# A change to a kernel

A Trainium2 kernel in raw Bass. Each change is traced through the code before it is run; then its result is given, and at the end why.

## The inputs

From the reference program:

~~~python
D_MODEL = 1024
BATCH = 1
SEQ = 128
DEPTH = 1
DEC_BATCH = 1
DEC_SEQ = 512
PAST_LEN = 256
GRID_W = 64
D_ATTN = D_MODEL // 2
HEAD_DIM = 64
N_HEADS_A = D_ATTN // HEAD_DIM
WIN_ROWS = 8
WIN_COLS = 16
D_POOL = D_MODEL // 4
POOL_WINDOWS = (2, 4, 8, 16)
POOL_GROUP_DIM = D_POOL // len(POOL_WINDOWS)
D_CONV = D_MODEL // 4
CONV_WIDTH = 31
D_MIX = D_ATTN + D_POOL + D_CONV
D_IN = 3 * D_ATTN + D_POOL + 2 * D_CONV
N_EXPERTS = 16
N_GROUPS = 4
EXPERTS_PER_GROUP = N_EXPERTS // N_GROUPS
TOP_K = 2
D_FF = 512
EPS = 1e-6
kernel_name = "hybrid_natten_pool_conformer_moe_diffusion_step"
_drawn_inputs = setup_inputs
def setup_inputs(seed: int = 0) -> dict:
    key = jax.random.key(seed)
    ks = jax.random.split(key, 32)
    def nrm(k, shape, s):
        return jax.random.normal(k, shape, jnp.float32) * s
    return {
        "x_prompt": nrm(ks[0], (BATCH, SEQ, D_MODEL), 1.0),
        "x_sample": nrm(ks[1], (DEC_BATCH, DEC_SEQ, D_MODEL), 1.0),
        "cache_k": nrm(ks[2], (DEC_BATCH, DEPTH, PAST_LEN, N_HEADS_A, HEAD_DIM), 1.0),
        "cache_v": nrm(ks[3], (DEC_BATCH, DEPTH, PAST_LEN, N_HEADS_A, HEAD_DIM), 1.0),
        "c": nrm(ks[4], (DEC_BATCH, D_MODEL), 1.0),
        "c_ctx": nrm(ks[5], (D_MODEL,), 1.0),
        "w_ada": nrm(ks[6], (DEPTH, D_MODEL, 6 * D_MODEL), 0.5 * D_MODEL ** -0.5),
        "b_ada": nrm(ks[7], (DEPTH, 6 * D_MODEL), 0.02),
        "norm1_g": 1.0 + nrm(ks[8], (DEPTH, D_MODEL), 0.1),
        "norm2_g": 1.0 + nrm(ks[9], (DEPTH, D_MODEL), 0.1),
        "w_in": nrm(ks[10], (DEPTH, D_MODEL, D_IN), D_MODEL ** -0.5),
        "w_out": nrm(ks[11], (DEPTH, D_MIX, D_MODEL), D_MIX ** -0.5),
        "rpb": nrm(ks[12], (DEPTH, N_HEADS_A, 2 * WIN_ROWS - 1, 2 * WIN_COLS - 1), 0.1),
        "pool_w": nrm(ks[13], (DEPTH, len(POOL_WINDOWS), POOL_GROUP_DIM, POOL_GROUP_DIM), POOL_GROUP_DIM ** -0.5),
        "pool_scale": 1.0 + nrm(ks[14], (DEPTH, D_POOL), 0.1),
        "conv_w": nrm(ks[15], (DEPTH, CONV_WIDTH, D_CONV), CONV_WIDTH ** -0.5),
        "conv_b": nrm(ks[16], (DEPTH, D_CONV), 0.02),
        "conv_ln_g": 1.0 + nrm(ks[17], (DEPTH, D_CONV), 0.1),
        "conv_ln_b": nrm(ks[18], (DEPTH, D_CONV), 0.02),
        "conv_pw_w": nrm(ks[19], (DEPTH, D_CONV, D_CONV), D_CONV ** -0.5),
        "conv_pw_b": nrm(ks[20], (DEPTH, D_CONV), 0.02),
        "w_router": nrm(ks[21], (D_MODEL, N_EXPERTS), D_MODEL ** -0.5),
        "b_router": nrm(ks[22], (N_EXPERTS,), 0.01),
        "moe_w_gate": nrm(ks[23], (DEPTH, N_EXPERTS, D_MODEL, D_FF), D_MODEL ** -0.5),
        "moe_w_up": nrm(ks[24], (DEPTH, N_EXPERTS, D_MODEL, D_FF), D_MODEL ** -0.5),
        "moe_w_down": nrm(ks[25], (DEPTH, N_EXPERTS, D_FF, D_MODEL), D_FF ** -0.5),
        "final_g": 1.0 + nrm(ks[26], (D_MODEL,), 0.1),
    }
def setup_inputs(seed=0):
    import zlib
    import numpy as np
    out = dict(_drawn_inputs(seed))
    spreads = {}
    factors = {'cache_k': 3.01,
     'rpb': 8.0,
     'pool_scale': 2.688,
     'conv_b': 6.061,
     'conv_ln_g': 2.879,
     'conv_ln_b': 6.258,
     'conv_pw_b': 8.0}
    for name, (base, spread) in spreads.items():
        noise = np.random.default_rng([zlib.crc32(name.encode()), seed]).standard_normal(out[name].shape)
        drawn = base * np.exp(spread * noise) if base else spread * noise
        out[name] = __import__('jax').numpy.asarray(drawn.astype(out[name].dtype))
    for name, factor in factors.items():
        out[name] = (out[name] * factor).astype(out[name].dtype)
    return out
~~~

## The kernel

This version passes the check below. Parts that the changes do not touch are left out, as marked.

~~~python
from contextlib import ExitStack
import numpy as np
import concourse.bass as bass
from concourse import mybir
from concourse.alu_op_type import AluOpType as ALU
ACT = mybir.ActivationFunctionType
F32 = mybir.dt.float32
U32 = mybir.dt.uint32
I32 = mybir.dt.int32
AX = mybir.AxisListType
P = 128
D = 1024
KD = D // P
NCTX = 128
NLAT = 512
NTOK = NLAT + NCTX
TT = NTOK // P
# ... lines 18 to 23 left out
NE, NG, EPG = 16, 4, 4
# ... lines 25 to 37 left out
EXTRA = 32
WIDE = 2
VISIT = [0, 1, 12, 2, 6, 7, 13, 3, 8, 9, 14, 4, 10, 11, 15, 5]
def held(c):
    return P if c > 96 else 96 if c > 64 else 64
def most_overflow():
    left, n = 2 * NTOK, 0
    for least in sorted(c + 1 + EXTRA * (p == WIDE) for p, c in enumerate(CAP)) + [P] * (2 * NTOK // P):
        if left < least:
            return n
        left, n = left - least, n + 1
MAXOV = most_overflow()
MAXOV += MAXOV % 2
NT = NE + MAXOV + 2
# ... lines 52 to 58 stand in the diff
CO, _o = {}, 0
for _n, _w in CW:
    CO[_n] = (_o, _o + _w)
    _o += _w
# ... lines 63 to 111 left out
def fill_plan(evacuation):
    plan = [(("vec",), "D")]
# ... lines 114 to 135 left out
    for i in range(1, TT + LAG):
        if 1 < i < TT:
            plan.append((("wo", i, 0), "D"))
        if i >= LAG:
            plan += [(("hT", i - LAG, 0), "A"), (("hT", i - LAG, 1), "A")]
        if i < TT:
            plan.append((("wo", i, 1), "D"))
        if i >= TT:
# ... lines 144 to 150 stand in the diff
STEPS = PAIRS + 3
BESIDE = {0: [("pw", 0)], 1: [("pw", 1)], 2: [("pwc",)], 3: [("ada", 9)], 4: [("adT", 9)], 15: [("modT",)],
          PAIRS + 1: [("Sc", 0), ("Sc", 1)], PAIRS + 2: [("wo", 0, 0)]}
PLAN = fill_plan(False)
TAKEN = fill_plan(True)
NTH = {key: n for n, (key, _) in enumerate(PLAN)}
# ... lines 157 to 176 left out
def build(nc, t):
    ctx = ExitStack()
    def sb(name, shape, dt=F32):
# ... lines 180 to 182 left out
    bank = [ctx.enter_context(nc.psum_tensor(f"bank{i}", [P, 512], F32)) for i in range(8)]
# ... lines 184 to 186 left out
    rb = sb("rb", [P, 16952])
    rc = sb("rc", [P, KD * NTOK])
    re = sb("re", [P, 5440])
# ... lines 190 to 193 left out
    adr = sb("adr", [P, P])
    mod = sb("mod", [P, 6, 2, KD])
# ... lines 196 to 203 left out
    wts = sb("wts", [P, 2, TT])
# ... lines 205 to 207 left out
    def K(name):
        return cst[:, CO[name][0]:CO[name][1]]
    def V(name):
        return (vecT if name in dict(VR) else cwT)[:, VO[name][0]:VO[name][0] + VO[name][1]]
    ident = K("ident")
    hT = ra[:, :].rearrange("p (k n) -> p k n", k=KD)
    bc = ra[:, 0:4096].rearrange("p (b n) -> p b n", b=4)
# ... lines 215 to 227 left out
    pts = cuts[11].rearrange("p (b n) -> p b n", b=2)
    hT0 = cuts[9].rearrange("p (k n) -> p k n", k=KD)
    ckr = cuts[10][:, 0:1024].rearrange("p (j n) -> p j n", j=2)
    odd = rb[:, 0:12288].rearrange("p (q n) -> p q n", q=3)
# ... lines 232 to 240 stand in the diff
    junk = re[:, 2048:3072]
    junk2 = ra[:, 4096:5120]
    e0, e1, e2, e3 = 2 * LC, 2 * LC + 2 * NTOK, 2 * LC + 2 * NTOK + 2 * NACC, 2 * LC + 4 * NTOK + 2 * NACC
    yc = re[:, 0:e0].rearrange("p (m n) -> p m n", m=2)
    sg = re[:, e0:e1].rearrange("p (m n) -> p m n", m=2)
    acc = re[:, e1:e2].rearrange("p (m n) -> p m n", m=2)
# ... lines 247 to 254 left out
    yo = re[:, 0:2048].rearrange("p (b n) -> p b n", b=2)
    gs = re[:, 2048:3072].rearrange("p (b n) -> p b n", b=2)
    hidT = re[:, 3072:4096].rearrange("p (b f n) -> p b f n", b=2, f=FC)
    wset = [[slots[:, s, :] for s in EVEN], [odd[:, q, :] for q in range(3)]]
    fy = slots[:, :, :].rearrange("p a b -> p (a b)")[:, 0:2 * TT * D].rearrange("p (c k n) -> p c k n", c=TT, k=2)
# ... lines 260 to 267 stand in the diff
    S = {n: sem(n) for n in """cst_in rest_in w3_in vec_in cw_in small_in poolw_in cachek_in cachev_in rpb_in rpad_out rwin_out raw_in bc_in bc2_in
        psum_full evac_a evac_d cond_zero cond_ready ssq_ready ms_ready sqrt_ready xn_ready mod_ready h_ready h0_ready
# ... lines 270 to 277 stand in the diff
    w_odd = [sem(f"w_odd{i}") for i in range(3)]
    x_in = [sem(f"x_in{i}") for i in range(TT)]
    h2_out = [sem(f"h2_out{i}") for i in range(2)]
    xg_in = [sem(f"xg_in{i}") for i in range(2)]
    y_out = [sem(f"y_out{i}") for i in range(2)]
    fy_in = [sem(f"fy_in{i}") for i in range(TT)]
    def chained(eng, name):
        n = [0]
        def link(ins):
            n[0] += 1
            ins.then_inc(S[name], 1)
            eng.wait_ge(S[name], n[0])
        return link
    def filled(eng, *key):
        eng.wait_ge(S["psum_full"], NTH[key] + 1)
        return bank[BANK[key]]
    def emptied(eng, *key):
        eng.wait_ge(S["evac_a" if WHO[key] == "A" else "evac_d"], TURN[key])
# ... lines 296 to 303 left out
    def ge(eng, s, n):
        if not (isinstance(n, int) and n <= 0):
            eng.wait_ge(S[s] if isinstance(s, str) else s, n)
# ... lines 307 to 320 left out
    def turn(i, b):
        return 2 * i + b if isinstance(i, int) else NE
    def place(n):
        return VISIT[n] if n < NE else n
# ... lines 325 to 336 left out
    def y_stored(i, b):
        if isinstance(i, int):
            return stored(b, 2 * i + b) + 16 * max(0, i - NE // 2)
        return i * 16 + (stored(b, NE) - 16 * (NE // 2))
    block = ctx.enter_context(nc.Block())
    @block.sync
    def _(sp):
        sp.dma_start(cst[:, 0:P], t["consts"][:, 0:P]).then_inc(S["cst_in"], 16)
        for n, (key, _) in enumerate(LOADS):
# ... lines 346 to 363 left out
            if kind == "ada":
                src = t["w_ada"][0].rearrange("(k p) n -> p k n", p=P)[:, :, 512 * j:512 * j + 512]
            elif kind == "in":
                src = t["w_in"][0].rearrange("(k p) n -> p k n", p=P)[:, :, 512 * j:min(512 * j + 512, 2304)]
            else:
                src = t["w_out"][0].rearrange("(k p) n -> p k n", p=P)[:, 4 * j:4 * j + 4, :]
            if n == 13:
# ... lines 371 to 374 left out
                for c in (96, 64):
                    at_q = [q for q in range(NE) if held(CAP[q]) == c]
                    rest = t["yd"][at_q[0] * P:(at_q[-1] + 1) * P, :].rearrange("(q p) n -> p q n", p=P)[c:P]
                    sp.dma_start(rest, cuts[11][0:P - c, :].unsqueeze(1).to_broadcast([P - c, len(at_q), D])).then_inc(
                        S["zeros_out"], 16)
            k, w = src.shape[1], src.shape[2]
            if key == ("in", 3):
                dst = slots[:, SLOT[n], :].rearrange("p (k n) -> p k n", k=KD)
                sp.dma_start(dst[:, 0:2], src[:, 0:2]).then_inc(S["w3_in"], 16)
                sp.dma_start(dst[:, 2:KD], src[:, 2:KD]).then_inc(w_slot[SLOT[n]], 16)
                continue
            sp.dma_start(slots[:, SLOT[n], 0:k * w].rearrange("p (k n) -> p k n", k=k), src).then_inc(w_slot[SLOT[n]], 16)
# ... lines 387 to 394 left out
        for q in range(3):
            sp.wait_ge(S["psum_full"], NTH[LOADS[NLOAD - 3 + q][1]] + 1)
            load(0, q, 0)
            if q == 0:
                emptied(sp, "aT", 4)
                load(1, 0, 1)
                for r in (1, 2):
                    src = t["w_ada"][0].rearrange("(k p) n -> p k n", p=P)[:, :, 512 * (9 + r):512 * (10 + r)]
                    sp.dma_start(odd[:, r, :].rearrange("p (k n) -> p k n", k=KD), src).then_inc(w_odd[r], 16)
        for r in (1, 2):
            sp.wait_ge(S["psum_full"], NTH["ada", 9 + r] + 1)
            if r == 2:
                for b in range(2):
# ... lines 408 to 415 stand in the diff
                if isinstance(tile, int) and tile == WTILE:
                    sp.wait_ge(S["more_y_evac"], 1)
                    for q in range(4):
                        sp.dma_start(t["yd"][MORE * P:MORE * P + EXTRA, 256 * q:256 * q + 256],
                                     yo2[32 * q:32 * q + 32, :]).then_inc(S["more_out"], 16)
                return
            row = place(tile) * P
            for h in range(2):
                sp.dma_start(t["yd"][row:row + 64, 512 * h:512 * h + 512],
                             yo[64 * h:64 * h + 64, b, 0:512]).then_inc(y_out[b], 16)
            if held(cap(tile)) == 96:
                for q in range(4):
                    sp.dma_start(t["yd"][row + 64:row + 96, 256 * q:256 * q + 256],
                                 yo[32 * q:32 * q + 32, b, 512:768]).then_inc(y_out[b], 16)
        for tile in range(NE - 2):
# ... lines 431 to 433 left out
            at_n = 1 + MAXOV + place(tile + 2) - 2
            e = sp.value_load(oi[0:1, at_n:at_n + 1], min_val=0, max_val=NE - 1)
            sp.wait_ge(S["gu_full"], tile * 4 + 2)
            load(b, 0, e)
            sp.wait_ge(S["gu_full"], tile * 4 + 4)
            load(b, 1, e)
            sp.wait_ge(S["y_full"], tile * 2 + 2)
# ... lines 441 to 443 left out
        def load_more(b, tile, n):
            at_n = slice(n + 1, n + 2) if isinstance(n, int) else bass.ds(n + 1, 1)
            e = sp.value_load(oi[0:1, at_n], min_val=0, max_val=NE - 1)
            sp.wait_ge(S["gu_full"], tile * 4 + 2)
            load(b, 0, e)
            sp.wait_ge(S["gu_full"], tile * 4 + 4)
            load(b, 1, e)
            sp.wait_ge(S["y_full"], tile * 2 + 2)
# ... lines 452 to 482 left out
    def _(act):
        link = chained(act, "act_chain")
        sc = nc.scalar
        def evac(out, in_, func=ACT.Copy, last=True, **kw):
            ins = sc.activation(out, in_, func, **kw)
            if last:
                ins.then_inc(S["evac_a"], 1)
        o = 0
        for name, rows in VR:
            src = t[name]
            if len(src.shape) == 2:
                src = src[0]
# ... lines 495 to 607 left out
        for m in range(2):
            evac(mT[:, 4 + m, NLAT:NTOK], b[:, m * P:(m + 1) * P], ACT.Identity, last=m == 1,
                 scale=V("pool_scale")[:, m:m + 1])
# ... lines 611 to 680 left out
        def xt_out(i, b):
            c = cap(turn(i, b))
            act.wait_ge(S["xt_full"], i * 4 + (2 * b + 1))
            ge(act, "gu_full", i * 8 + (4 * b - 4))
            sc.activation(xt[:, b, 0:4, 0:c], bank[0][:, :].rearrange("p (k n) -> p k n", k=4)[:, :, 0:c],
                          ACT.Copy).then_inc(S["xt_evac_a"], 1)
        def tiles(i, b):
            c = cap(turn(i, b))
            wide = turn(i, b) == WTILE
            n = c + EXTRA * wide
            ge(act, "hid_done", i * 4 + (2 * b - 2))
            for h in range(2):
                act.wait_ge(S["gu_full"], i * 8 + (4 * b + (2 if small(turn(i, b)) else h + 1)))
                if small(turn(i, b)):
                    sc.activation(gs[:, b, P * h:P * h + P], bank[2][:, P * h:P * h + P], ACT.Silu).then_inc(S["silu_done"], 1)
                    continue
                if wide:
                    sc.activation(gs2[:, 2 * h:2 * h + 2], halves(bank[2 + h], n)[:, :, P:n], ACT.Silu)
                sc.activation(halves(gs[:, b, 2 * c * h:], c), halves(bank[2 + h], n)[:, :, 0:c],
                              ACT.Silu).then_inc(S["silu_done"], 1)
            xt_out(i + b, 1 - b)
            if turn(i, b) == WTILE - 1:
# ... lines 703 to 711 stand in the diff
            if small(turn(i, b)):
                act.wait_ge(S["hidT_full"], smalls(turn(i, b)))
# ... lines 714 to 738 stand in the diff
    @block.vector
    def _(dve):
        link = chained(dve, "dve_chain")
        v = nc.vector
        def evac(out, in_):
            v.tensor_copy(out, in_).then_inc(S["evac_d"], 1)
# ... lines 745 to 753 left out
        def mean_of(i):
# ... lines 755 to 760 left out
            v.tensor_scalar(ss[:, 0, i:i + 1], ss[:, 0, i:i + 1], 1.0 / D, EPS, ALU.mult, ALU.add).then_inc(S["ms_ready"], 1)
# ... lines 762 to 827 left out
            emptied(dve, "S", 8 * tile + 7)
# ... lines 829 to 852 left out
        def add_mixed(i, hf):
# ... lines 854 to 856 left out
            cols = slice(512 * hf, 512 * hf + 512)
# ... lines 858 to 911 left out
        def beats(values, groups, out):
            w = 16 * groups
            mine = values.rearrange("p (g e) -> p g e", g=groups).unsqueeze(3).to_broadcast([P, groups, 4, 4])
# ... lines 915 to 949 left out
        ex, rk, ofs, jt, row, til, ov, tt_, sl = (q10[:, q] for q in range(9))
# ... lines 951 to 956 left out
        rank, rows = ranks[:, 0:n], ranks[:, n:]
# ... lines 958 to 963 left out
        v.tensor_tensor(firsthot, three(sel2[:, 0:n])[:, :, 0:2], K("tok").unsqueeze(2).to_broadcast([P, TT, 2]),
                        ALU.mult).then_inc(S["tiles_hot"], 1)
# ... lines 966 to 971 left out
        tab = room[:, 0:48].rearrange("p (t e) -> p t e", t=3)
# ... lines 973 to 1015 left out
        link(v.scalar_tensor_tensor(tt_, tt_, float(NE), bs, ALU.add, ALU.subtract))
        link(v.tensor_tensor(tt_, tt_, ov, ALU.mult))
        link(v.tensor_tensor(til, bs, tt_, ALU.add))
        link(v.tensor_scalar(ov, ov, -1.0, 1.0, ALU.mult, ALU.add))
        link(v.scalar_tensor_tensor(ov, rk, float(P), ov, ALU.is_ge, ALU.mult))
        link(v.scalar_tensor_tensor(row, ov, -float(P), row, ALU.mult, ALU.add))
# ... lines 1022 to 1032 stand in the diff
        tv = pa_[:, 64:64 + MAXOV * NE].rearrange("p (j e) -> p j e", j=MAXOV)
        jj = K("iota")[:, 0:MAXOV].unsqueeze(2).to_broadcast([P, MAXOV, NE])
        def row16(ap):
            return ap.unsqueeze(1).to_broadcast([P, MAXOV, NE])
# ... lines 1037 to 1048 left out
        for k in range(2):
            link(v.tensor_tensor(tmp, aff, hot[:, k], ALU.mult))
            link(v.tensor_reduce(wts[:, k, :], three(tmp), AX.X, ALU.add))
        link(v.tensor_tensor(pf[:, 1, 0:TT], wts[:, 0, :], wts[:, 1, :], ALU.add))
# ... lines 1053 to 1064 stand in the diff
            ge(dve, "gu_full", i * 8 + (4 * b - 4))
            v.tensor_copy(xt[:, b, 4:8, 0:c],
                          bank[1][:, :].rearrange("p (k n) -> p k n", k=4)[:, :, 0:c]).then_inc(S["xt_evac_d"], 1)
# ... lines 1068 to 1074 stand in the diff
        def tiles(i, b):
            c = cap(turn(i, b))
            wide = turn(i, b) == WTILE
            n = c + EXTRA * wide
            ge(dve, "y_full", i * 4 + (2 * b - 2))
            for h in range(2):
                dve.wait_ge(S["silu_done"], i * 4 + (2 * b + h + 1))
                dve.wait_ge(S["gu_full"], i * 8 + (4 * b + (4 if small(turn(i, b)) else h + 3)))
                if small(turn(i, b)):
                    cols = slice(P * h, P * h + P)
                    v.tensor_tensor(hid[:, b, cols], gs[:, b, cols], bank[3][:, cols], ALU.mult).then_inc(S["hid_done"], 1)
# ... lines 1086 to 1088 left out
                v.tensor_tensor(hidT[:, b, 2 * h:2 * h + 2, 0:c], halves(gs[:, b, 2 * c * h:], c),
                                halves(bank[6 + h], n)[:, :, 0:c], ALU.mult).then_inc(S["hid_done"], 1)
            if small(turn(i, b)):
                dve.wait_ge(S["hidT_full"], smalls(turn(i, b)))
                v.tensor_copy(hidT[:, b, 1:FC:2, 0:64],
# ... lines 1094 to 1109 stand in the diff
            v.tensor_scalar(ss[:, 0, c:c + 1], ss[:, 0, c:c + 1], 1.0 / D, EPS, ALU.mult, ALU.add).then_inc(S["ms3_ready"], 1)
        def inverse(c):
            dve.wait_ge(S["sqrt3_ready"], c + 1)
            v.reciprocal(ss[:, 2, c:c + 1], ss[:, 1, c:c + 1]).then_inc(S["rms3_ready"], 1)
        def finished(c):
# ... lines 1115 to 1138 stand in the diff
        finished(TT - 1)
    @block.gpsimd
    def _(pool):
        link = chained(pool, "pool_chain")
# ... lines 1143 to 1147 left out
        for name, rows in VR2:
            src = t[name]
            if len(src.shape) == 2:
                src = src[0]
            o = VO[name][0]
            pool.dma_start(cwrow[o:o + rows, :], src.rearrange("(a p) -> a p", p=P)).then_inc(S["cw_in"], 16)
# ... lines 1154 to 1164 left out
        g.memset(re[:, 0:e0], 0.0).then_inc(S["pads_ready"], 1)
        def modulation(vec, a=0, n=KD):
            emptied(pool, "adT", 2 * vec + (a + n) // 4 - 1)
            m = mod[:, vec, :, a:a + n]
            def both(rows):
# ... lines 1170 to 1185 left out
        flat = t["rwin"].rearrange("q h a w -> (q h a w)")
# ... lines 1187 to 1225 left out
        def row(vec, who):
            r = (2 * vec + who) * KD
            return t["modr"][r:r + KD, :].rearrange("a b -> (a b)").unsqueeze(0).to_broadcast([P, D])
# ... lines 1229 to 1241 left out
        pool.dma_start(t["modr"][0:48, :], mrow).then_inc(S["mrow_out"], 16)
        pool.wait_ge(S["mrow_out"], 16)
        for q, (vec, who) in enumerate(((0, 1), (0, 0), (2, 1), (1, 1))):
            pool.dma_start(bc[:, q, :], row(vec, who)).then_inc(S["bc_in"], 16)
        emptied(pool, "aT", 4)
        for q, vec in enumerate((2, 1)):
            pool.dma_start(bc2[:, q, :], row(vec, 0)).then_inc(S["bc2_in"], 16)
        for i in range(TT):
            if i < TT - 1:
                pool.wait_ge(S["hn_ready"], i + 1)
                g.tensor_tensor(h2[:, i % 2, :], h2[:, i % 2, :], bc[:, 3, :], ALU.add).then_inc(S["h2_ready"], 1)
                pool.wait_ge(S["h2_ready"], i + 1)
            else:
                pool.wait_ge(S["h2_last"], 1)
            pool.dma_start(t["h2d"][i * P:(i + 1) * P, :], h2[:, i % 2, :]).then_inc(h2_out[i % 2], 16)
        def gate_rows():
# ... lines 1258 to 1265 stand in the diff
            c, at_n = P, bass.ds(tile, 1)
            if isinstance(tile, int):
                c, at_n = cap(tile), slice(place(tile), place(tile) + 1)
            g.tensor_copy(gi[:, b:b + 1], ridx[:, at_n]).then_inc(S["gi_ready"], 1)
            pool.wait_ge(S["gi_ready"], tile - 1)
            pool.sem_inc(S["gi_seen"], 1)
            g.indirect_dma_start(xg[0:c, b, :], None, t["h2d"],
                                 bass.IndirectOffsetOnAxis(ap=gi[0:c, b:b + 1], axis=0)).then_inc(xg_in[b], 16)
        modulation(5)
        for b in range(2):
# ... lines 1276 to 1287 stand in the diff
        def overflow(i, b):
            tiles(i, b)
            pool.wait_ge(xg_in[b], i * 16 + 32)
# ... lines 1291 to 1295 left out
        for c in range(TT):
            for k in range(2):
                g.indirect_dma_start(fy[:, c, k, :], None, t["yd"],
                                     bass.IndirectOffsetOnAxis(ap=slot_u[:, k, c:c + 1], axis=0)).then_inc(fy_in[c], 16)
        pool.wait_ge(S["vcache_out"], 16)
    @block.tensor
    def _(pe):
        mm = nc.tensor.matmul
        def take(*key):
            if PRIOR[key] is not None:
                emptied(pe, *PRIOR[key])
            return bank[BANK[key]]
        def give(ins):
            ins.then_inc(S["psum_full"], 1)
# ... lines 1310 to 1477 left out
        def score(pair):
            tile, m = pair // 4, pair % 4
            rows = [slice(64 * u, 64 * u + 64) for u in range(2)]
# ... lines 1481 to 1537 left out
        def logits(last):
            b = take("lgT", last)
            for k in range(KD):
                for q in (k % 4,) if last else range(4):
                    tok = slice((TT - 1) * P, TT * P) if last else slice(q * P, (q + 1) * P)
# ... lines 1543 to 1583 left out
        pe.wait_ge(S["tiles_hot"], 1)
        for e in range(2):
            b = take("first", e)
            pe.wait_ge(S["rows_hot"], e + 1)
# ... lines 1588 to 1593 stand in the diff
            b = take("table")
            pe.wait_ge(S["tiles_hot"], 2)
# ... lines 1596 to 1602 stand in the diff
                pe.wait_ge(xg_in[b], i * 16 + 16)
                ge(pe, "xt_evac_a", i * 2 + b)
                ge(pe, "xt_evac_d", i * 2 + b)
            c = cap(turn(i, b))
            for q in range(4):
                ins = nc.tensor.transpose(bank[hf][:, q * P:q * P + c], xg[0:c, b, 4 * hf + q:D:KD], ident[0:c, 0:c])
            ins.then_inc(S["xt_full"], 1)
# ... lines 1610 to 1615 left out
        def gate_up(q, w, rows, n):
            parts = 1 if n >= P else 2
            m = P // parts
            for h in range(2):
# ... lines 1620 to 1625 left out
                ins.then_inc(S["gu_full"], 1)
        def gate_up_small(to, w, rows):
            for k in range(KD):
                for h in range(2):
                    ins = mm(to[64 * h:64 * h + 64, 0:256], rows[:, k, 0:64], w[:, k, 256 * h:256 * h + 256],
                             start=k == 0, stop=k == KD - 1)
                    if k == KD - 1:
                        ins.then_inc(S["gu_full"], 1)
# ... lines 1634 to 1653 left out
        def tiles(i, b):
            c = cap(turn(i, b))
            wide = turn(i, b) == WTILE
            rows = xt[:, b, :, :]
            n = c + EXTRA * wide
            w = weights(i, b, 0)
            pe.wait_ge(S["xt_evac_a"], i * 2 + (b + 1))
            pe.wait_ge(S["xt_evac_d"], i * 2 + (b + 1))
            if wide:
                pe.wait_ge(S["more_xt_evac"], 1)
            if turn(i, b) == WTILE + 1:
                pe.wait_ge(S["more_y_evac"], 1)
            if small(turn(i, b)):
                gate_up_small(bank[2], w, rows)
                gate_up_small(bank[3], weights(i, b, 1), rows)
            else:
                gate_up(2, w, rows, n)
# ... lines 1671 to 1687 stand in the diff
                    ins = nc.tensor.transpose(bank[6 + h][:, 0:P], hid[:, b, P * h:P * h + P], ident)
                ins.then_inc(S["hidT_full"], 1)
            xT(i + b, 1 - b, 1)
            if turn(i, b) == WTILE - 1:
                pe.wait_ge(S["xt_evac_a"], i * 2 + (b + 2))
                pe.wait_ge(S["more_in"], 16)
                for q in range(KD):
                    ins = nc.tensor.transpose(bank[0][:, EXTRA * q:EXTRA * q + EXTRA], xg2[:, q:D:KD],
                                              ident[0:EXTRA, 0:EXTRA])
# ... lines 1697 to 1703 stand in the diff
                pe.wait_ge(S["sel_evac_d"], 1)
            ht = hidT[:, b]
            def later():
                if small(turn(i, b)):
# ... lines 1708 to 1715 stand in the diff
                pe.wait_ge(S["hid_done"], i * 4 + (2 * b + 1))
            if held(c) == P:
                down_rows(0, wd, ht, later).then_inc(S["y_full"], 1)
                if wide:
                    down_quarters(bank[2], wd, hidT2).then_inc(S["more_y"], 1)
                down_rows(1, wd, ht, None).then_inc(S["y_full"], 1)
            elif held(c) == 96:
                down_halves(bank[4], wd, ht, 0, 512, (0, 1, 2, 3), later).then_inc(S["y_full"], 1)
                down_quarters(bank[5], wd, ht[:, :, 64:96]).then_inc(S["y_full"], 1)
            else:
                down_halves(bank[4], wd, ht, 0, 256, (0, 2, 1, 3), later).then_inc(S["y_full"], 1)
                down_halves(bank[5], wd, ht, 256, 256, (0, 2, 1, 3), None).then_inc(S["y_full"], 1)
        for hf in range(2):
# ... lines 1729 to 1748 stand in the diff
        "w_out", "rpb", "pool_w", "pool_scale", "conv_w", "conv_b", "conv_ln_g", "conv_ln_b", "conv_pw_w",
        "conv_pw_b", "w_router", "b_router", "moe_w_gate", "moe_w_up", "moe_w_down", "final_g"]
_OUTS = [("y_prompt", (1, NCTX, D)), ("y_sample", (1, NLAT, D)), ("new_k", (1, 1, NCTX, H, DH)),
         ("new_v", (1, 1, NCTX, H, DH))]
_SCRATCH = [("h2d", (NTOK, D)), ("yd", (BIG * P, D)), ("modr", (64, P)), ("rpad", (120, 48)), ("rwin", (8, H, 8, 48))]
# ... lines 1754 to 1763 left out
    for name, shape in _OUTS:
        t[name] = nc.dram_tensor(f"out_{name}", shape, F32, kind="ExternalOutput").ap()
    for name, shape in _SCRATCH:
# ... lines 1767 to 1770 left out
~~~

## The check

Each version is built for the chip and then run in the instruction-level simulator with its race detector on. The run must end, and the outputs must be finite and agree with the reference within bounds. A version can fail by a data race, a semaphore race, a deadlock, NaN or inf, wrong values, a read of memory that it has not written, or a refusal by the build. The simulator fills memory that was never written with NaN and refuses most reads of bytes that still belong to an earlier tile.

## Change 1, to the kernel above

~~~diff
--- before.py
+++ after.py
@@ -52,7 +52,7 @@
 MORE = NE + MAXOV
 BIG = MORE + 1
 WTILE = VISIT.index(WIDE)
-FIRST = 2
+FIRST = 3
 RING = 6
 CW = [("ident", P), ("tri", P), ("ones", P), ("iota", P), ("tok", TT), ("tie", 16),
       ("edge", 32), ("invw", 2), ("mask", 3 * 256), ("thr", 8), ("fold", 16), ("caps", NE - 2)]
@@ -144,7 +144,7 @@
             plan += [(("lgT", i - TT), "A"), (("lg", i - TT), "A")]
     for j in (10, 11):
         plan += [(("ada", j), "A"), (("adT", j), "A")]
-    plan += [(("rank",), "D"), (("first", 0), "D"), (("first", 1), "D"), (("table",), "D"), (("gateT",), "A")]
+    plan += [(("rank",), "D"), (("first", 0), "D"), (("first", 1), "D"), (("gateT",), "A"), (("table",), "D")]
     return plan
 LAG = 2
 PAIRS = 2 * H
@@ -232,9 +232,8 @@
     bc2 = rb[:, 12288:14336].rearrange("p (b n) -> p b n", b=2)
     h2 = rb[:, 14336:16384].rearrange("p (b n) -> p b n", b=2)
     rowhot = rb[:, 12288:12288 + 10 * P].rearrange("p (b n) -> p b n", b=10)
-    tilehot = rb[:, 13568:13568 + 10 * NT].rearrange("p (b n) -> p b n", b=10)
+    tilehot = rb[:, 15616:15616 + 20 * NT].rearrange("p (b s n) -> p b s n", b=10, s=2)
     firsthot = rb[:, 14100:14110].rearrange("p (a e) -> p a e", e=2)
-    before = rb[:, 13568 + 10 * NT:13568 + 10 * NT + (TT + 1) * NE]
     up, s1, s2 = (rc[:, i * 2 * LP:(i + 1) * 2 * LP].rearrange("p (m n) -> p m n", m=2) for i in range(3))
     mT = rc[:, :].rearrange("p (k n) -> p k n", k=KD)
     xn = re[:, 0:2048].rearrange("p (b n) -> p b n", b=2)
@@ -260,8 +259,14 @@
     xg2 = ra[0:EXTRA, 3072:4096]
     gs2, hidT2 = (ra[:, o:o + P].rearrange("p (f n) -> p f n", f=FC) for o in (4352, 4608))
     yo2 = ra[:, 4736:4992]
-    diag = rb[:, 14336:14336 + 2 * TT * P].rearrange("p (k c n) -> p k c n", k=2, c=TT)
+    g_half = rb[:, 14336:15360].rearrange("p (s n) -> p s n", s=2)
+    tabs = rb[:, 15360:15360 + 6 * NT + 2]
+    tab_row, tab_half, tab_quarter = (tabs[:, 2 * NT * q:2 * NT * q + 2 * NT].rearrange("p (s n) -> p s n", s=2)
+                                      for q in range(3))
+    tab_more = tabs[:, 6 * NT:6 * NT + 2]
     picked = rb[:, 15616:15616 + NTOK]
+    g_quarter = rb[:, 16256:16768].rearrange("p (s n) -> p s n", s=2)
+    scale = re[:, 4096:5120]
     ylast = ra[:, 3072:4096]
     pa_, pb_ = ra[:, 4096:4416], ra[:, 4416:4736]
     rw = re[:, 5120:5440]
@@ -270,8 +275,8 @@
         pads_ready rpad_ready ones_ready tap_done df_ready sq_ready sd_ready yn_ready
         act_ready bm_ready smax_done pv_done spread_ready mixed_ready o_free expc_done mrow_out kcache_out vcache_out
         ssq2_ready ms2_ready sqrt2_ready hn_ready h2_ready h2_last tiles_hot rows_hot route_ready ridx_ready oi_ready
-        xt_full xt_evac_a xt_evac_d gu_full silu_done hid_done hidT_full hidT_evac_a hidT_evac_d y_full y_evac_a y_evac_d bcend_in
-        sel_ready sel_full sel_evac_a sel_evac_d diag_ready sum_ready x2_ready ssq3_ready ms3_ready sqrt3_ready rms3_ready out_ready out_done
+        xt_full xt_evac_a xt_evac_d gu_full silu_done hid_done hidT_full hidT_evac_a hidT_evac_d y_full y_left y_right bcend_in
+        sel_ready sel_full sel_evac_a sel_evac_d tab_ready sum_ready x2_ready ssq3_ready ms3_ready sqrt3_ready rms3_ready out_ready out_done
         more_in more_xt more_xt_evac more_y more_y_evac more_out
         zeros_ready zeros_out moe_stored over_stored gi_seen xg_seen gi_ready dve_chain pool_chain act_chain""".split()}
     w_slot = [sem(f"w_slot{i}") for i in range(3)]
@@ -408,8 +413,8 @@
                     sp.wait_ge(xg_in[b], 16)
             load(1, r, 1)
         def store(b, tile):
-            sp.wait_ge(S["y_evac_a"], tile + 1)
-            sp.wait_ge(S["y_evac_d"], tile + 1)
+            sp.wait_ge(S["y_left"], tile + 1)
+            sp.wait_ge(S["y_right"], tile + 1)
             if not isinstance(tile, int) or held(cap(tile)) == P:
                 row = place(tile) * P if isinstance(tile, int) else tile * P
                 sp.dma_start(t["yd"][bass.ds(row, P), :], yo[:, b, :]).then_inc(y_out[b], 16)
@@ -703,9 +708,6 @@
                 act.wait_ge(S["more_xt"], 1)
                 sc.activation(xt[:, 1 - b, :, P:P + EXTRA], bank[0][:, 0:256].rearrange("p (k n) -> p k n", k=KD),
                               ACT.Copy).then_inc(S["more_xt_evac"], 1)
-            if turn(i, b) == 0:
-                b_ = filled(act, "gateT")
-                evac(adr[0:16, :], b_[0:16, 0:P])
             if turn(i, b) == 1:
                 act.wait_ge(S["sel_full"], 1)
                 sc.activation(picked[:, 0:512], bank[4][:, :], ACT.Copy).then_inc(S["sel_evac_a"], 1)
@@ -714,25 +716,15 @@
                 ge(act, "y_full", i * 4 + (2 * b - 2))
                 sc.activation(hidT[:, b, 0:FC:2, 0:64], bank[6][:, 0:P].rearrange("p (f n) -> p f n", f=2),
                               ACT.Copy).then_inc(S["hidT_evac_a"], 1)
-            act.wait_ge(S["y_full"], i * 4 + (2 * b + 1))
-            ge(act, y_out[b], y_stored(i, b))
-            w = 256 if held(c) == 64 else 512
-            if turn(i, b) == NE - 1:
-                sc.activation(ylast[:, 0:512], bank[4][:, :], ACT.Copy).then_inc(S["y_evac_a"], 1)
-                act.wait_ge(S["y_full"], 2 * NE)
-                sc.activation(ylast[:, 512:D], bank[5][:, :], ACT.Copy).then_inc(S["y_evac_d"], 1)
-            else:
-                sc.activation(yo[:, b, 0:w], bank[4][:, 0:w], ACT.Copy).then_inc(S["y_evac_a"], 1)
-            if wide:
-                act.wait_ge(S["more_y"], 1)
-                sc.activation(yo2, bank[2][:, 0:256], ACT.Copy).then_inc(S["more_y_evac"], 1)
+        b = filled(act, "gateT")
+        evac(adr[0:16, :], b[0:16, 0:P])
         xt_out(0, 0)
         act.wait_ge(S["xt_full"], 2)
         sc.activation(xt[:, 0, 4:8, 0:P], bank[1][:, :].rearrange("p (k n) -> p k n", k=4), ACT.Copy).then_inc(S["xt_evac_d"], 1)
         over_tiles(act, tiles)
         sc.activation(ss[:, 1, 0:1], ss[:, 1, 0:1], ACT.Sqrt)
         for d in range(TT):
-            act.wait_ge(S["x2_ready"], d + 1)
+            act.wait_ge(S["x2_ready"], 2 * d + 2)
             sc.activation(fy[:, d, 1, :], x[:, d, :], ACT.Square, accum_out=ss[:, 0, d:d + 1]).then_inc(S["ssq3_ready"], 1)
             act.wait_ge(S["ms3_ready"], d + 1)
             sc.activation(ss[:, 1, d:d + 1], ss[:, 0, d:d + 1], ACT.Sqrt).then_inc(S["sqrt3_ready"], 1)
@@ -1022,11 +1014,13 @@
         link(v.scalar_tensor_tensor(til, ov, float(MORE - WIDE), til, ALU.mult, ALU.add))
         link(v.scalar_tensor_tensor(sl, til, float(P), row, ALU.mult, ALU.add))
         link(v.tensor_copy(slot_u[:, :, :], sl))
-        th = tilehot.rearrange("p (k c) n -> p k c n", k=2)
+        th = tilehot.rearrange("p (k c) s n -> p k c s n", k=2)[:, :, :, 1]
+        for b in range(2):
+            dve.wait_ge(h2_out[b], 16 * (3 - b))
         link(v.tensor_tensor(th, K("iota")[:, 0:NT].unsqueeze(1).unsqueeze(1).to_broadcast([P, 2, TT, NT]),
                              til.unsqueeze(3).to_broadcast([P, 2, TT, NT]), ALU.is_equal))
-        v.tensor_tensor(th, th, K("tok").unsqueeze(1).unsqueeze(3).to_broadcast([P, 2, TT, NT]),
-                        ALU.mult).then_inc(S["tiles_hot"], 1)
+        v.tensor_tensor(tilehot.rearrange("p (k c) s n -> p k c s n", k=2)[:, :, :, 0], th,
+                        K("tok").unsqueeze(1).unsqueeze(3).to_broadcast([P, 2, TT, NT]), ALU.mult)
         rows_of(row)
         names = room[:, 968:968 + 1 + MAXOV + 14]
         link(v.tensor_copy(names[:, 0:1], upto[:, 15:16]))
@@ -1053,12 +1047,11 @@
         link(v.reciprocal(pf[:, 1, 8:8 + TT], pf[:, 1, 0:TT]))
         for k in range(2):
             link(v.tensor_tensor(wts[:, k, :], wts[:, k, :], pf[:, 1, 8:8 + TT], ALU.mult))
-        for b in range(2):
-            dve.wait_ge(h2_out[b], 16 * (3 - b))
-        v.tensor_tensor(diag, ident.unsqueeze(1).unsqueeze(1).to_broadcast([P, 2, TT, P]),
-                        wts[:, :, :].unsqueeze(3).to_broadcast([P, 2, TT, P]), ALU.mult).then_inc(S["diag_ready"], 1)
+        v.tensor_tensor(th, th, wts[:, :, :].unsqueeze(3).to_broadcast([P, 2, TT, NT]), ALU.mult).then_inc(S["tiles_hot"], 1)
         b = filled(dve, "table")
         evac(ridx[:, 2:NT], b[:, 2:NT])
+        v.tensor_scalar(tab_row[:, 0], b[:, 0:NT], float(NLAT), None, ALU.is_ge)
+        v.tensor_copy(tab_row[:, 1], b[:, NT:2 * NT]).then_inc(S["tab_ready"], 1)
         def xt_out(i, b):
             c = cap(turn(i, b))
             dve.wait_ge(S["xt_full"], i * 4 + (2 * b + 2))
@@ -1068,7 +1061,6 @@
         def selection():
             mine = ov
             link(v.tensor_scalar(mine, til, float(VISIT[-1]), None, ALU.is_equal))
-            link(v.tensor_tensor(mine, mine, wts[:, :, :], ALU.mult))
             hots = rowhot.rearrange("p (k i) n -> p k i n", k=2)
             link(v.tensor_tensor(hots, hots, mine.unsqueeze(3).to_broadcast([P, 2, TT, P]), ALU.mult))
             v.tensor_tensor(hots[:, 0], hots[:, 0], hots[:, 1], ALU.add).then_inc(S["sel_ready"], 1)
@@ -1094,16 +1086,48 @@
                               bank[7][:, 0:P].rearrange("p (f n) -> p f n", f=2)).then_inc(S["hidT_evac_d"], 1)
             if turn(i, b) == 1:
                 dve.wait_ge(S["sel_full"], 1)
+                link(v.tensor_copy(tabs[:, 2 * NT:6 * NT + 2], bank[5][:, P:P + 4 * NT + 2]))
                 v.tensor_copy(picked[:, 512:NTOK], bank[5][:, 0:P]).then_inc(S["sel_evac_d"], 1)
             xt_out(i + b, 1 - b)
             if turn(i, b) == 0:
                 selection()
-            if turn(i, b) == NE - 1:
-                return
+            if turn(i, b) == 0:
+                dve.wait_ge(S["bcend_in"], 16 * 8)
+                dve.wait_ge(S["tab_ready"], 1)
+                for rows in (bc, g_half, g_quarter):
+                    link(v.tensor_tensor(rows[:, 0], rows[:, 0], rows[:, 1], ALU.subtract))
+            at_n = place(turn(i, b)) if turn(i, b) < NE else i * 2 + b
+            left, right = {P: ((tab_row, bc, 512),) * 2, 96: ((tab_half, g_half, 512), (tab_quarter, g_quarter, 256)),
+                           64: ((tab_half, g_half, 256),) * 2}[held(c)]
+            def gates(to, tab, rows, n):
+                link(v.scalar_tensor_tensor(scale[:, to:to + n], rows[:, 0, 0:n], tab_at(tab, 0), rows[:, 1, 0:n],
+                                            ALU.mult, ALU.add))
+            def tab_at(tab, s):
+                return tab[:, s, bass.ds(at_n, 1)]
+            ge(dve, "y_left", i * 2 + b)
+            ge(dve, "y_right", i * 2 + b)
+            if held(c) == 96:
+                gates(0, *left)
+                gates(512, *right)
+            else:
+                gates(0, left[0], left[1], 2 * left[2])
+            out = ylast if turn(i, b) == NE - 1 else yo[:, b, :]
+            dve.wait_ge(S["y_full"], i * 4 + (2 * b + 1))
+            ge(dve, y_out[b], y_stored(i, b))
+            w = left[2]
+            v.scalar_tensor_tensor(out[:, 0:w], bank[4][:, 0:w], tab_at(left[0], 1), scale[:, 0:w],
+                                   ALU.mult, ALU.mult).then_inc(S["y_left"], 1)
+            if wide:
+                dve.wait_ge(S["y_left"], WTILE + 1)
+                link(v.scalar_tensor_tensor(scale[:, 0:256], g_quarter[:, 0, :], tab_more[:, 0:1], g_quarter[:, 1, :],
+                                            ALU.mult, ALU.add))
+                dve.wait_ge(S["more_y"], 1)
+                v.scalar_tensor_tensor(yo2, bank[2][:, 0:256], tab_more[:, 1:2], scale[:, 0:256],
+                                       ALU.mult, ALU.mult).then_inc(S["more_y_evac"], 1)
             dve.wait_ge(S["y_full"], i * 4 + (2 * b + 2))
-            ge(dve, y_out[b], y_stored(i, b))
-            a, w = {P: (512, 512), 96: (512, 256), 64: (256, 256)}[held(c)]
-            v.tensor_copy(yo[:, b, a:a + w], bank[5][:, 0:w]).then_inc(S["y_evac_d"], 1)
+            n = right[2]
+            v.scalar_tensor_tensor(out[:, w:w + n], bank[5][:, 0:n], tab_at(right[0], 1), scale[:, w:w + n],
+                                   ALU.mult, ALU.mult).then_inc(S["y_right"], 1)
         over_tiles(dve, tiles)
         def mean_square(c):
             dve.wait_ge(S["ssq3_ready"], c + 1)
@@ -1115,24 +1139,20 @@
             dve.wait_ge(S["rms3_ready"], c + 1)
             v.scalar_tensor_tensor(fy[:, c, 1, :], x[:, c, :], ss[:, 2, c:c + 1], bc[:, 2, :],
                                    ALU.mult, ALU.mult).then_inc(S["out_ready"], 1)
-        dve.wait_ge(S["bcend_in"], 16 * 3)
-        for c in range(FIRST):
-            dve.wait_ge(fy_in[c], 32)
-            link(v.tensor_scalar(fy[:, c, 1, :], fy[:, c, 1, :], wts[:, 1, c:c + 1], None, ALU.mult))
-            link(v.scalar_tensor_tensor(fy[:, c, 0, :], fy[:, c, 0, :], wts[:, 0, c:c + 1], fy[:, c, 1, :], ALU.mult, ALU.add))
-            link(v.tensor_tensor(fy[:, c, 0, :], fy[:, c, 0, :], bc[:, 0, :], ALU.mult))
-            link(v.tensor_tensor(x[:, c, :], x[:, c, :], fy[:, c, 0, :], ALU.add))
         for c in range(TT):
+            if c < FIRST:
+                dve.wait_ge(fy_in[c], 32)
+                for k in range(2):
+                    link(v.tensor_tensor(x[:, c, :], x[:, c, :], fy[:, c, k, :], ALU.add))
             if c >= 1:
                 mean_square(c - 1)
             for hf in range(2):
                 dve.wait_ge(S["sum_ready"], 2 * c + hf + 1)
                 cols = slice(512 * hf, 512 * hf + 512)
-                link(v.tensor_tensor(fy[:, c, 0, cols], bank[(2, 6, 0)[c % 3] + hf][:, :], bc[:, 0 if c < 4 else 1, cols], ALU.mult))
+                v.tensor_tensor(x[:, c, cols], x[:, c, cols], bank[(2, 6, 0)[c % 3] + hf][:, :],
+                                ALU.add).then_inc(S["x2_ready"], 1)
             if c >= 1:
                 inverse(c - 1)
-            v.tensor_tensor(x[:, c, :], x[:, c, :], fy[:, c, 0, :], ALU.add).then_inc(S["x2_ready"], 1)
-            if c >= 1:
                 finished(c - 1)
         mean_square(TT - 1)
         inverse(TT - 1)
@@ -1258,8 +1278,14 @@
             emptied(pool, "gateT")
             pool.dma_start(t["modr"][48:64, :], adr[0:16, :]).then_inc(S["mrow_out"], 16)
             pool.wait_ge(S["mrow_out"], 32)
-            for q, src in enumerate((row(3, 1), row(3, 0), t["final_g"].rearrange("(a n) -> a n", a=1).to_broadcast([P, D]))):
-                pool.dma_start(bc[:, q, :], src).then_inc(S["bcend_in"], 16)
+            both = t["modr"][48:64, :].rearrange("(s a) b -> s (a b)", s=2)
+            for to, parts in ((bc[:, 0:2, :], 1), (g_half, 2), (g_quarter, 4)):
+                m, w = P // parts, D // parts
+                for h in range(parts):
+                    pool.dma_start(to[m * h:m * h + m], both[:, w * h:w * h + w].unsqueeze(0).to_broadcast([m, 2, w])).then_inc(
+                        S["bcend_in"], 16)
+            pool.dma_start(bc[:, 2, :], t["final_g"].rearrange("(a n) -> a n", a=1).to_broadcast([P, D])).then_inc(
+                S["bcend_in"], 16)
         pool.wait_ge(h2_out[0], 16 * 3)
         pool.wait_ge(h2_out[1], 16 * 2)
         def gather(b, tile):
@@ -1276,12 +1302,11 @@
             emptied(pool, "first", b)
             g.indirect_dma_start(xg[:, b, :], None, t["h2d"],
                                  bass.IndirectOffsetOnAxis(ap=ridx[:, b:b + 1], axis=0)).then_inc(xg_in[b], 16)
+        gate_rows()
         emptied(pool, "table")
         def tiles(i, b):
             pool.wait_ge(S["xt_full"], i * 4 + (2 * b + 2))
             gather(b, i * 2 + (2 + b))
-            if turn(i, b) == 1:
-                gate_rows()
             if turn(i, b) == WTILE - 2:
                 g.indirect_dma_start(xg2, None, t["h2d"],
                                      bass.IndirectOffsetOnAxis(ap=ridx[0:EXTRA, MORE:MORE + 1], axis=0)).then_inc(S["more_in"], 16)
@@ -1588,6 +1613,9 @@
             for q in range(TT):
                 ins = mm(b[:, 0:2], rowhot[:, e * TT + q, :], firsthot[:, q, :], start=q == 0, stop=q == TT - 1)
             give(ins)
+        b = take("gateT")
+        pe.wait_ge(S["mod_ready"], 8)
+        give(nc.tensor.transpose(b[0:16, 0:P], mod[:, 5, :, :].rearrange("p s k -> p (s k)"), ident))
         keep_warm(12)
         emptied(pe, "first", 1)
         def table():
@@ -1596,7 +1624,8 @@
             for q in range(10):
                 if q % TT == 0:
                     pe.wait_ge(S["rows_hot"], q // TT + 3)
-                ins = mm(b[:, 0:NT], rowhot[:, q, :], tilehot[:, q, :], start=q == 0, stop=q == 9)
+                ins = mm(b[:, 0:2 * NT], rowhot[:, q, :], tilehot[:, q, :, :].rearrange("p s n -> p (s n)"),
+                         start=q == 0, stop=q == 9)
             give(ins)
         def xT(i, b, hf):
             if hf == 0:
@@ -1671,17 +1700,22 @@
                 gate_up(6, weights(i, b, 1), rows, n)
             if turn(i, b) == 0:
                 table()
-                b_ = take("gateT")
-                pe.wait_ge(S["mod_ready"], 8)
-                give(nc.tensor.transpose(b_[0:16, 0:P], mod[:, 5, :, :].rearrange("p s k -> p (s k)"), ident))
             xT(i + b, 1 - b, 0)
             if turn(i, b) == 1:
                 pe.wait_ge(S["sel_ready"], 1)
-                pe.wait_ge(S["y_evac_a"], 1)
-                pe.wait_ge(S["y_evac_d"], 1)
+                pe.wait_ge(S["y_left"], 1)
+                pe.wait_ge(S["y_right"], 1)
                 for q in range(4):
                     nc.tensor.transpose(bank[4][:, q * P:(q + 1) * P], rowhot[:, q, :], ident)
-                nc.tensor.transpose(bank[5][:, 0:P], rowhot[:, 4, :], ident).then_inc(S["sel_full"], 1)
+                nc.tensor.transpose(bank[5][:, 0:P], rowhot[:, 4, :], ident)
+                flat = tabs[:, 0:2 * NT]
+                for o, rows, n, vals in ((0, slice(0, 64), 2, flat), (2 * NT, slice(64, 96), 4, flat),
+                                         (4 * NT, slice(0, EXTRA), 4, flat[:, MORE:2 * NT:NT])):
+                    m = P // n
+                    for h in range(n):
+                        ins = mm(bank[5][m * h:m * h + m, P + o:P + o + vals.shape[1]], ident[:, rows], vals,
+                                 start=True, stop=True)
+                ins.then_inc(S["sel_full"], 1)
             if small(turn(i, b)):
                 for h in range(2):
                     pe.wait_ge(S["hid_done"], i * 4 + (2 * b + h + 1))
@@ -1697,7 +1731,7 @@
                 ins.then_inc(S["more_xt"], 1)
             wd = weights(i, b, 2)
             if turn(i, b) == 0:
-                emptied(pe, "table")
+                pe.wait_ge(S["tab_ready"], 1)
                 emptied(pe, "gateT")
             if turn(i, b) == 1:
                 pe.wait_ge(S["sel_evac_a"], 1)
@@ -1708,8 +1742,8 @@
                     pe.wait_ge(S["hidT_evac_d"], smalls(turn(i, b)))
                 else:
                     pe.wait_ge(S["hid_done"], i * 4 + (2 * b + 2))
-            ge(pe, "y_evac_a", i * 2 + b)
-            ge(pe, "y_evac_d", i * 2 + b)
+            ge(pe, "y_left", i * 2 + b)
+            ge(pe, "y_right", i * 2 + b)
             if small(turn(i, b)):
                 pe.wait_ge(S["hidT_evac_a"], smalls(turn(i, b)))
             else:
@@ -1729,20 +1763,19 @@
             xT(0, 0, hf)
         keep_warm(4)
         over_tiles(pe, tiles)
-        pe.wait_ge(S["diag_ready"], 1)
         keep_warm(4)
         for c in range(TT):
             if c >= FIRST:
                 pe.wait_ge(fy_in[c], 32)
             if c >= 2:
-                pe.wait_ge(S["x2_ready"], max(1, c - 2))
+                pe.wait_ge(S["x2_ready"], max(2, 2 * c - 4))
             for hf in range(2):
                 cols = slice(512 * hf, 512 * hf + 512)
                 to = bank[(2, 6, 0)[c % 3] + hf]
                 for q in range(2) if c >= FIRST else ():
-                    mm(to[:, :], diag[:, q, c, :], fy[:, c, q, cols], start=q == 0, stop=False)
+                    mm(to[:, :], ident, fy[:, c, q, cols], start=q == 0, stop=False)
                 if c == 0:
-                    pe.wait_ge(S["y_evac_d" if hf else "y_evac_a"], NE)
+                    pe.wait_ge(S["y_right" if hf else "y_left"], NE)
                 mm(to[:, :], picked[:, c * P:(c + 1) * P], ylast[:, cols], start=c < FIRST, stop=True).then_inc(S["sum_ready"], 1)
     ctx.close()
 _INS = ["x_prompt", "x_sample", "cache_k", "cache_v", "c", "c_ctx", "w_ada", "b_ada", "norm1_g", "norm2_g", "w_in",
~~~

### Trace

1. Hunks in order.
- `FIRST` 2 to 3; `("gateT",)` is planned before `("table",)`.
- rb: `tilehot` doubles and moves to 15616, `before` and `diag` go; `g_half` 14336, `tabs` 15360, `g_quarter` 16256; `scale` is re 4096:5120.
- Semaphores: `y_left`, `y_right`, `tab_ready` replace `y_evac_*`, `diag_ready`.
- sp `store`: waits renamed. ACT: gateT evacuation moves before the turns, y copies removed, x2 count doubled.
- DVE: weights enter `th`, tables built, y scaled while leaving banks 4/5/2, final sum simplified.
- Pool: `gate_rows` moves ahead of the table and makes eight loads. PE: gateT earlier, table 2*NT wide, tables spread through bank 5, identity in the final sum.

2. Space in rb. Does `tilehot` reach `g_quarter`, which Pool may load while PE still reads `tilehot`? `tilehot` ends at 15616 + 20*NT, so NT must be at most 32. `CAP` is left out; `gate_up_small` reads `rows[:, k, 0:64]` and `down_quarters` reads `ht[:, :, 64:96]`, which show the widths held, 64 and 96, but not every capacity. On a guess of four 64s, six 96s and the full tiles at 128, `most_overflow` subtracts 4*65 + 6*97 = 842 from 1280, leaving 438; three of 129 leave 51, so n is 13, rounded to 14; an n of 14 would give the same. NT = 16+14+2 = 32 and `tilehot` ends at 16256 exactly. `tabs` ends at 15360+194 = 15554, below 15616. `g_quarter` ends at 16768, below 16952. The split is a guess, since the `CAP` line is not printed.

3. Old bytes. `h2` holds 14336:16384. DVE now waits `dve.wait_ge(h2_out[b], 16 * (3 - b))`, 48 and 32, before the first `th` write; tiles 0, 2, 4 and 1, 3 give exactly these. Pool waits the same counts before the gathers and `gate_rows`. `picked` over `tilehot` is written after `sel_full`, in PE order after the table matmuls. Other views of rb 16384:16768 and re 4096:5120 are not all printed.

4. The plan swap. PE gives first 0, first 1, gateT, then table in turn 0, agreeing with `PLAN`. ACT fills gateT before `xt_out(0, 0)`. Can the wait `mod_ready` 8 form a cycle? Pool runs `modulation(5)` before either first gather and before `gate_rows`, so PE gets it. Pool then waits gateT, which needs only PE and ACT. No cycle. The ring assignment is left out; the two neighbours exchange places, and PE waits for both `tab_ready` and gateT before turn 0's down matmuls.

5. Table values. `th` becomes the 0/1 tile mark under s=1, its product with tok goes to s=0, and later `th` is multiplied by weights before `tiles_hot` reaches 2. Several linked instructions lie between the unlinked read of `th` and its in-place rewrite, so the rewrite follows completion. The matmul gives token in 0:NT and weight in NT:2*NT. DVE reads the bank after `evac_d`; could PE overwrite it? PE now waits `tab_ready`, attached to the last of the three reads. Closed.

6. Gate rows. adr row s*8+k goes to modr 48 onward, and `both` is [2, 1024]. Loads number 1+2+4+1 = 8, matching `16 * 8`. The old row(3,1) served c below 4, so s=1 is latent and s=0 context. The subtraction gives context minus latent; the flag `>= NLAT` selects it. Row 512 gives context, 511 latent. `g_half` partition block h takes columns 512h, and `g_quarter` block q columns 256q, matching the stores. Each subtraction is linked before `gates` reads.

7. Turn 0 on DVE: hid products, `xt_out(0,1)` at `xt_full` 4, selection, `bcend_in` 128, `tab_ready`, scale, then `y_full` 1 and 2. PE issues both xT halves before down, so `xt_full` 4 arrives. The pair `y_left`, `y_right` reaches 1. `tab_at` reads `tab_row` behind a completion wait, which matters because the Trainium skill's VectorE page says a same-engine read-after-write needs one.

8. Turn 1. PE waits `sel_ready`, `y_left` 1 and `y_right` 1 before writing banks 4 and 5; DVE finished turn 0 on its own, so no deadlock. Bank 5 columns run to 128 + 4*32 + 2 = 258, within 512. Each spreading matmul is a closed group with `start=True`, so clearing bits over the bank damages no open accumulation, as the Trainium skill's PSUM page describes (data are kept). Output blocks of 64 and 32 start on quadrants. `flat[:, MORE:2 * NT:NT]` takes columns 30 and 62, two values, the flag and the weight at `MORE`. DVE copies 130 columns to `tabs[:, 2*NT:6*NT+2]`, also 130, under a link, then signals `sel_evac_d`, which PE awaits before down. Turn 2, the first 64-row tile, therefore reads a complete `tab_half`.

9. Are scale buffers overwritten early? Before each `gates`, DVE waits both y counts of the previous turns. At WTILE = 3, place 2 is a full tile: the left half uses 0:512, the wait `y_left` 4 precedes rewriting `scale[:, 0:256]`, and the right half still uses 512:1024. PE emits `more_y` between the y halves, and the next turn waits `more_y_evac`. A middle 96 tile writes scale 0:512 and 512:768, consumed with w=512, n=256. A 64 tile uses 0:256 and 256:512.

10. Operands: each new scaling has one PSUM tensor, one SBUF tensor and a [P,1] fp32 SBUF scalar, within the one-PSUM-input rule. For overflow turns `turn(i, b) < NE` is false, so `at_n` is `i * 2 + b`, possibly in a register. Is a register address accepted in the scalar position? `ridx[:, at_n]` shows a tensor input so addressed; the Trainium skill does not say for pointer scalars. This remains the main build uncertainty. Constant `bass.ds` already occurs in `store`.

11. Removed ACT y work: gs reuse still has `hid_done`, xt has `gu_full`, hidT has its own `y_full` wait. `ylast` keeps two increments, with `y_left` reaching 16 before PE's first final matmul and `y_right` before its second. `before` has no printed use; its absence in omitted lines cannot be inspected.

12. Final sum. For c = 0, 1, 2 DVE adds both fetched rows with links, and PE starts with `picked`. For c = 3, 4 PE adds identity times both rows. Bank reuse: c=3 needs `x2_ready` 2, c=4 needs 4, matching two increments for c=0 and c=1. ACT waits 2, then 10 at d=4. Removing weights from `mine` avoids weighting twice. The junk square over `fy[:, d, 1]` follows DVE's linked reads or PE's `sum_ready`. `bc[:, 2]` was awaited in turn 0.

13. No printed line produces a fault. The riskiest new access is `g_quarter` beside live `tilehot`, closed by NT = 32 under `20 * NT`. Register scalars and omitted aliases leave moderate risk. The forecast is a pass.

Verdict before the run: it passes the check (chance of passing: 75 in 100).

### Result

The version deadlocked.

~~~text
DeadlockException: Deadlock detected!
simulate(): machine quiescent with 27 timeline(s) still parked — deadlock:
  core 0 I-1480: parked on SemWait { wait: SyncWait { sync_type: semaphore, id: 176, ant_name: Some("x2_ready"), wait_mode: sem_ge_imm, wait_value: Some(2), wait_reg: None }, receive_overhead_ns: 8 }
  core 0 I-2712: parked on SemWait { wait: SyncWait { sync_type: semaphore, id: 196, ant_name: Some("dve_chain"), wait_mode: sem_ge_imm, wait_value: Some(208), wait_reg: None }, receive_overhead_ns: 7 }
[cut]
~~~

## Trying a fix

The message, cut after two of 27 parked timelines, shows one wait for `x2_ready` 2 and one for `dve_chain` 208. The first fits ACT's d = 0 wait, or PE's at c = 2; DVE raises `x2_ready` only in the final sum. The second is DVE's own chain. `link` raises its target at each traced call, while some overflow turns carry a run-time `i` (`turn` returns NE for it), so their body likely runs a data-dependent number of times. The change's `link` in `gates` is traced there; passes not run leave later targets unreachable, likely at the first linked add for c = 0. A repair by a wait needs an increment and a target that both follow the turn. The new links for turns 0, 1 and `WTILE` are static and stay.

~~~diff
--- before.py
+++ after.py
@@ -278,5 +278,5 @@
         xt_full xt_evac_a xt_evac_d gu_full silu_done hid_done hidT_full hidT_evac_a hidT_evac_d y_full y_left y_right bcend_in
         sel_ready sel_full sel_evac_a sel_evac_d tab_ready sum_ready x2_ready ssq3_ready ms3_ready sqrt3_ready rms3_ready out_ready out_done
-        more_in more_xt more_xt_evac more_y more_y_evac more_out
+        more_in more_xt more_xt_evac more_y more_y_evac more_out scale_ready
         zeros_ready zeros_out moe_stored over_stored gi_seen xg_seen gi_ready dve_chain pool_chain act_chain""".split()}
     w_slot = [sem(f"w_slot{i}") for i in range(3)]
@@ -1101,6 +1101,6 @@
                            64: ((tab_half, g_half, 256),) * 2}[held(c)]
             def gates(to, tab, rows, n):
-                link(v.scalar_tensor_tensor(scale[:, to:to + n], rows[:, 0, 0:n], tab_at(tab, 0), rows[:, 1, 0:n],
-                                            ALU.mult, ALU.add))
+                return v.scalar_tensor_tensor(scale[:, to:to + n], rows[:, 0, 0:n], tab_at(tab, 0), rows[:, 1, 0:n],
+                                              ALU.mult, ALU.add)
             def tab_at(tab, s):
                 return tab[:, s, bass.ds(at_n, 1)]
@@ -1108,8 +1108,10 @@
             ge(dve, "y_right", i * 2 + b)
             if held(c) == 96:
-                gates(0, *left)
-                gates(512, *right)
+                link(gates(0, *left))
+                last = gates(512, *right)
             else:
-                gates(0, left[0], left[1], 2 * left[2])
+                last = gates(0, left[0], left[1], 2 * left[2])
+            last.then_inc(S["scale_ready"], 1)
+            dve.wait_ge(S["scale_ready"], i * 2 + (b + 1))
             out = ylast if turn(i, b) == NE - 1 else yo[:, b, :]
             dve.wait_ge(S["y_full"], i * 4 + (2 * b + 1))
~~~

Each turn now raises `scale_ready` once and waits for `i * 2 + (b + 1)`, the counting already used for `y_left`, so skipped or repeated overflow turns leave `dve_chain` exact. The first write of a 96 turn keeps its static link. The patch needs one more semaphore; with `x2_ready` at id 176 the 256 should suffice. The final sum never completed in the failing run, so a second fault there or in omitted aliases could still show. Chance of passing: 80 in 100.

The patched version failed with a data race.

~~~text
PsumBankConflict: PSUM bank conflict (core 0): PE WRITE(bank0) and the earlier Activation READ(bank0) both use PSUM bank 0, partitions 0-31, and nothing orders them: the earlier instruction is Activation instruction #251 and engine PE is only synchronized with Activation instructions through #250. Two engines may not access one 2048-byte PSUM bank within the same 32-partition quadrant at the same time, reads included and whether or not their bytes overlap (here partitions 0-127 on Activation and 0-127 on PE): the bank is one single-ported RAM per partition and the hardware does not arbitrate. On trn2 the NEFF runs to completion and NRT reports TRAINIUM_NC_ERROR_TYPE_PSUM_COLLISION (NRT_EXEC_COMPLETED_WITH_ERR, code 1004), a colliding read can return corrupted data and a colliding Activation or DVE write is mostly dropped; measured for every pairing of a PE write, an Activation read or write and a DVE read or write in one block, clean across quadrants and across banks. Order the two with a semaphore wait, or put them on different banks. (neuron-cc's scheduler fences such pairs, in a p
~~~

### A second try, on top of the first

The first fault is gone: the new message, cut at its end, names no parked wait and shows a fault it likely hid. PE writes bank 0 beside ACT's read #251, being ordered only through #250. `xt_out` closes each ACT turn by reading bank 0; PE gets `hid_done`, and so both silus, but nothing later unless another turn waits `xt_evac_a`. After the last turn comes c = 2, with `(2, 6, 0)[c % 3]` giving bank 0 and only DVE's `x2_ready` awaited. Before the change, ACT copied y after `xt_out`, and PE's `y_evac_a` NE wait covered that read; `y_left` comes from DVE. A fixed `xt_evac_a` count misses run-time turns, whereas `ssq3_ready` 1 follows all ACT turns. Bank 1 is read by DVE, which raises `x2_ready` later.

~~~diff
--- before.py
+++ after.py
@@ -1772,4 +1772,6 @@
             if c >= 2:
                 pe.wait_ge(S["x2_ready"], max(2, 2 * c - 4))
+            if c == 2:
+                pe.wait_ge(S["ssq3_ready"], 1)
             for hf in range(2):
                 cols = slice(512 * hf, 512 * hf + 512)
~~~

ACT raises `ssq3_ready` first after its last bank 0 read, so PE's c = 2 write follows it. No cycle forms: that increment needs `x2_ready` 2, which needs only the c = 0 sums PE has already issued. Later increments come from ACT after the counted one. `keep_warm` is left out; if it wrote bank 0 it would still conflict, though it also runs just after `xT(0, 0, hf)`, so that is unlikely. Another lost ACT ordering remains possible. Chance of passing: 82 in 100.

The patched version passed the check.

The pass confirms both faults; no chip ran it, and the body of `over_tiles` is left out, so which overflow turns ran stays inferred. The patch cures them, with slightly more order than needed: c = 2 also waits for ACT's first Square. In the second try, "`xt_out` closes each ACT turn" fails (small turns copy `hidT` after it), and "NE wait covered that read" holds only for turn 15's read (`y_evac_a` NE cannot cover executed overflow turns). Its `x2_ready` 2 also needs the rows behind `fy_in[0]`, which DVE awaits before the c = 0 sums; no c = 2 write feeds them, so still no cycle forms.

## Why change 1 failed

The first rule comes from the code: a target that counts traced calls, as `link`'s does, fits only increments that execute exactly as often as they were traced. Before the change, the printed overflow path had no link, so the final-sum links were safe. A chip would hang too: the Trainium skill's hang page names unsatisfiable waits. More turns than traced would instead let waits pass early (not run).

The second rule is the Trainium skill's on PSUM: two engines' accesses to one bank and quadrant need an order, reads included. Before the change, turn 15's `y_evac_a` gave that order for its own `xt_out`. For executed overflow turns it likely came through `fy_in`, which c = 2 awaited while `FIRST` was 2, since `store` awaited ACT's y copies; the lines that join the stores to Pool's last gathers are left out. The change removed both paths.

The trace in hindsight. Step 10 saw that `at_n` is "possibly in a register" but asked only whether the operand is legal. Step 7 passed over the linked `gates` with the word "scale", step 9 checked the `scale` ranges and their reuse, and step 12 accepted the final links. None asked whether traced and executed counts agree, though `isinstance(n, int)` in `ge` and the register branch of `y_stored` showed that they need not. Step 13's "No printed line produces a fault" is therefore false.

Step 11 is also incomplete: it checked buffer reuse but not what the removed ACT copies proved to PE. Step 12 checked bank reuse for c = 3 and 4 and left out c = 2, which writes bank 0, last read by ACT, behind a count that only DVE raises.

To carry over. When a change puts a helper that counts at trace time into code that may run more or fewer times than it is traced, compare traced with executed increments for zero, one and several trips. When an engine's copies are removed, list what their semaphores proved to other engines.
